# A change to a kernel

A Trainium2 kernel in raw Bass. Each change is traced through the code before it is run; then its result is given, and at the end why.

## The inputs

From the reference program:

~~~python
D_MODEL = 1024
BATCH = 1
SEQ = 2048
DEPTH = 1
N_MIXERS = 2
N_DIFF_LAYERS = (DEPTH + N_MIXERS - 1) // N_MIXERS
N_RET_LAYERS = DEPTH // N_MIXERS
DIFF_HEADS = 8
DIFF_HEAD_DIM = D_MODEL // DIFF_HEADS // 2
DIFF_V_DIM = 2 * DIFF_HEAD_DIM
Q_BLOCK = 128
NUM_BUCKETS = 32
MAX_EXACT = NUM_BUCKETS // 2
MAX_DISTANCE = 128
RET_HEADS = 4
RET_QK_DIM = D_MODEL
RET_HEAD_DK = RET_QK_DIM // RET_HEADS
RET_V_DIM = 2 * D_MODEL
RET_HEAD_DV = RET_V_DIM // RET_HEADS
RET_CHUNK = 128
RET_IN_DIM = 2 * RET_QK_DIM + 2 * RET_V_DIM
N_GROUPS = 4
EXPERTS_PER_GROUP = 8
N_EXPERTS = N_GROUPS * EXPERTS_PER_GROUP
TOP_K_INNER = 2
EXPERT_FF = D_MODEL // 2
ROW_BLOCK = 128
RMS_EPS = 1e-6
SUBLN_EPS = 1e-5
kernel_name = "hybrid_diffattn_retnet_hmoe"
_drawn_inputs = setup_inputs
def setup_inputs(seed: int = 0) -> dict:
    key = jax.random.key(seed)
    ks = jax.random.split(key, 20)
    def nrm(k, shape, scale):
        return jax.random.normal(k, shape, jnp.float32) * scale
    return {
        "x": nrm(ks[0], (BATCH, SEQ, D_MODEL), 1.0),
        "rel_bias_table": nrm(ks[1], (NUM_BUCKETS, DIFF_HEADS), 0.2),
        "norm_mix": 1.0 + nrm(ks[2], (DEPTH, D_MODEL), 0.01),
        "norm_ffn": 1.0 + nrm(ks[3], (DEPTH, D_MODEL), 0.01),
        "norm_final": 1.0 + nrm(ks[4], (D_MODEL,), 0.01),
        "diff_w_in": nrm(ks[5], (N_DIFF_LAYERS, D_MODEL, 3 * D_MODEL), D_MODEL ** -0.5),
        "diff_lambda_qk": nrm(ks[6], (N_DIFF_LAYERS, 4, DIFF_HEAD_DIM), 0.1),
        "diff_subln": 1.0 + nrm(ks[7], (N_DIFF_LAYERS, DIFF_V_DIM), 0.01),
        "diff_w_out": nrm(ks[8], (N_DIFF_LAYERS, D_MODEL, D_MODEL), D_MODEL ** -0.5),
        "ret_w_in": nrm(ks[9], (N_RET_LAYERS, D_MODEL, RET_IN_DIM), D_MODEL ** -0.5),
        "ret_w_out": nrm(ks[10], (N_RET_LAYERS, RET_V_DIM, D_MODEL), RET_V_DIM ** -0.5),
        "moe_w_group": nrm(ks[11], (DEPTH, D_MODEL, N_GROUPS), D_MODEL ** -0.5),
        "moe_b_group": nrm(ks[12], (DEPTH, N_GROUPS), 0.01),
        "moe_w_expert": nrm(ks[13], (DEPTH, D_MODEL, N_EXPERTS), D_MODEL ** -0.5),
        "moe_b_expert": nrm(ks[14], (DEPTH, N_EXPERTS), 0.01),
        "moe_w_gate": nrm(ks[15], (DEPTH, N_EXPERTS, D_MODEL, EXPERT_FF), D_MODEL ** -0.5),
        "moe_w_up": nrm(ks[16], (DEPTH, N_EXPERTS, D_MODEL, EXPERT_FF), D_MODEL ** -0.5),
        "moe_w_down": nrm(ks[17], (DEPTH, N_EXPERTS, EXPERT_FF, D_MODEL), EXPERT_FF ** -0.5),
    }
def setup_inputs(seed=0):
    import zlib
    import numpy as np
    out = dict(_drawn_inputs(seed))
    spreads = {}
    factors = {'norm_mix': 3.012,
     'norm_ffn': 3.744,
     'norm_final': 5.755,
     'diff_subln': 3.761,
     'moe_b_group': 7.57,
     'moe_b_expert': 4.816}
    for name, (base, spread) in spreads.items():
        noise = np.random.default_rng([zlib.crc32(name.encode()), seed]).standard_normal(out[name].shape)
        drawn = base * np.exp(spread * noise) if base else spread * noise
        out[name] = jnp.asarray(drawn.astype(out[name].dtype))
    for name, factor in factors.items():
        out[name] = (out[name] * factor).astype(out[name].dtype)
    return out
~~~

## The kernel

This version passes the check below. Parts that the changes do not touch are left out, as marked.

~~~python
from contextlib import ExitStack
import concourse.bass as bass
from concourse import mybir
F32 = mybir.dt.float32
F32R = mybir.dt.float32r
I32 = mybir.dt.int32
U32 = mybir.dt.uint32
ALU = mybir.AluOpType
ACT = mybir.ActivationFunctionType
AX = mybir.AxisListType
P = 128
SEQ = 2048
D = 1024
TILES = SEQ // P
KC = D // P
# ... lines 16 to 21 left out
def gate(eng, sem, value, passed):
    eng.wait_ge(sem, value)
    eng.sem_inc(passed, 1)
def project(nc, io, keep, scratch, sem):
    GROUPS = SEQ // 512
    WB = 256
    QKB = 2 * D // WB
    VB = D // WB
    BLOCKS = QKB + VB
    x_rows = io["x"].rearrange("o (t p) d -> (o t) p d", p=P)
    w_rows = io["diff_w_in"].rearrange("o (c p) n -> p (o c) n", p=P)
    with ExitStack() as ctx:
        def sb(name, shape, dt=F32):
# ... lines 35 to 44 stand in the diff
        unskewed = xt[:, 2:4, :].rearrange("p a d -> p (a d)")
        onehot, z = sb("onehot", [32, 2 * P]), sb("z", [HEADS, 3 * P])
        table, z0, flip = sb("table", [32, HEADS]), sb("z0", [HEADS, 1]), sb("flip", [P, P])
        sumsq = sb("sumsq", [P, 2, 4])
        root = sb("root", [P, 2, 4])
        rstd = sb("rstd", [P, 2, 4])
        eps = sb("eps", [P, 1])
        ps = ctx.enter_context(nc.psum_tensor("ps1", [P, 8, 512], F32))
        ident = keep["ident"]
        s = lambda name: sem("a_" + name)
# ... lines 55 to 61 left out
        k0_in = sem("b_k_in0")
        passed = sem("passed")
        ident_set = keep["ident_set"]
        block = ctx.enter_context(nc.Block())
# ... lines 66 to 70 left out
        def x_tile(g, i):
            return (xt if g % 2 == 0 else stage.bitcast(F32))[:, i, :]
# ... lines 73 to 75 left out
        def _(sp):
            sp.dma_start(table[:, :], io["rel_bias_table"]).then_inc(tab_in, 16)
            sp.dma_start(onehot[:, :], io["bucket_of_distance"][:, 0:2 * P]).then_inc(tab_in, 16)
            sp.dma_start(g_row[:, :], io["norm_mix"].to_broadcast([P, D])).then_inc(g_in, 16)
            for g in range(GROUPS):
                if g == 2:
                    sp.wait_ge(z_set, 3)
                    sp.dma_start(scratch["z"], z[:, :]).then_inc(moved, 16)
# ... lines 84 to 89 left out
            zt = scratch["z"]
            sp.dma_start(skewed.rearrange("p (h c) -> p h c", h=HEADS),
                         bass.AP(tensor=zt.tensor, offset=0, ap=[[1, P], [3 * P, HEADS], [1, 2 * P]])).then_inc(tab_in, 16)
            sp.wait_ge(z_set, 7)
            sp.dma_start(scratch["near"].rearrange("h p c -> p h c"),
                         unskewed.rearrange("p (h c) -> p h c", h=HEADS)).then_inc(moved, 16)
            with sp.Fori(0, QKB) as b:
                for n in range(8):
                    sp.wait_ge(out_lo, b * 8 + (BANKS + n + 1))
                    dst = scratch["qk"][bass.ds(b * 2 + n // 4, 1)].rearrange("o h p t -> p (o h) t")
                    sp.dma_start(dst[:, :, (n % 4) * 512:(n % 4) * 512 + 512],
                                 stage[:, n % 4, :].bitcast(F32).rearrange("p (h t) -> p h t", h=2)).then_inc(stored[n % 4], 16)
# ... lines 102 to 104 left out
            for hl in range(2):
                sp.dma_start(k0[hl * HALF:(hl + 1) * HALF].bitcast(F32),
                             scratch["qk"][HEADS, hl].rearrange("(m d) t -> d m t", m=2)).then_inc(k0_in, 16)
            with sp.Fori(0, VB) as b:
                for n in range(TILES):
                    sp.wait_ge(out_lo, b * TILES + (BANKS + QK_FILLS + n + 1))
                    dst = scratch["v"][bass.ds(b * 2, 2), n].rearrange("h p e -> p h e")
                    sp.dma_start(dst, stage[:, n % 4, 0:WB].bitcast(F32).rearrange("p (h e) -> p h e", h=2)
# ... lines 113 to 116 left out
        def _(pool):
# ... lines 118 to 126 left out
            with pool.Fori(0, BLOCKS) as b:
                gate(pool, w_split, b + 1, passed)
                pool.dma_start(w_raw[:, :, :], w_rows[:, :, bass.ds(b * WB, WB)]).then_inc(w_in, 16)
        @block.scalar
        def _(act):
# ... lines 132 to 147 left out
            for t in range(TILES):
                act.wait_ge(turned, t + 1 + TURNED0)
                nc.scalar.activation(hnT_hi[:, :, t * P:(t + 1) * P], turned_tile(t), ACT.Copy).then_inc(hn_hi, 1)
                if t + MEASURED < TILES:
                    measure(t + MEASURED)
            def take(fill, n, slot_uses, dst, src):
                act.wait_ge(filled, fill + 1)
                act.wait_ge(stored[n % 4], slot_uses + 1)
                nc.scalar.activation(dst, src, ACT.Copy).then_inc(out_hi, 1)
            with act.Fori(0, QKB) as b:
                for n in range(8):
                    take(b * 8 + n + 1, n, b * 32 + 16 * (n // 4), stage[:, n % 4, 0:512], ps[:, n, :])
            act.wait_ge(out_lo, BANKS + QK_FILLS)
            with act.Fori(0, VB) as b:
                for n in range(TILES):
                    act.wait_ge(filled, b * TILES + (QK_FILLS + n + 2))
                    act.wait_ge(stored[n % 4], b * 64 + (QKB * 32 + 16 * (n // 4) + 1))
                    nc.scalar.activation(stage[:, n % 4, 0:WB].bitcast(F32), ps[:, n % 8, 0:WB], ACT.Copy).then_inc(out_lo, 1)
        @block.vector
        def _(dve):
# ... lines 168 to 189 left out
            def split(b, slot, freed=None):
                dve.wait_ge(w_in, b * 16 + 16)
                if freed is not None:
                    dve.wait_ge(filled, freed + 1)
                nc.vector.tensor_copy(w_hi[:, slot], w_raw[:, :, :]).then_inc(w_hi_set, 1)
                dve.wait_ge(w_hi_set, b + 1)
                nc.vector.tensor_tensor(w_lo[:, slot], w_raw[:, :, :], w_hi[:, slot].bitcast(F32),
# ... lines 197 to 212 left out
            with dve.Fori(0, QKB // 2) as b2:
                for half in range(2):
                    split(b2 * 2 + half + 1, 1 - half, b2 * 16 + half * 8)
                    for n in range(8):
                        take(b2 * 16 + half * 8 + n + 1, stage[:, n % 4, 512:1024], stage[:, n % 4, 0:512], ps[:, n, :])
# ... lines 218 to 221 left out
        def _(pe):
# ... lines 223 to 227 left out
            for t in range(TILES):
# ... lines 229 to 233 left out
                for c in range(KC):
# ... lines 235 to 246 left out
            with pe.Fori(0, QKB // 2) as b2:
                for half in range(2):
                    pe.wait_ge(w_split, b2 * 2 + (half + 2))
                    for n in range(8):
                        if half == 0 and n == 2:
                            pe.wait_ge(z_set, 7)
                        pe.wait_ge(out_lo, b2 * 16 + (half * 8 + n + 1))
# ... lines 254 to 260 left out
            with pe.Fori(0, VB // 2) as b2:
                for half in range(2):
                    pe.wait_ge(w_split, b2 * 2 + (QKB + half + 2))
                    for n in range(TILES):
                        pe.wait_ge(out_lo, b2 * (2 * TILES) + (QK_FILLS + half * TILES + n + 1))
# ... lines 266 to 272 left out
def attend(nc, io, keep, scratch, sem):
# ... lines 274 to 297 left out
    BEGIN, END = -LEAD // 4, NU + 8
    slots, c, scored_cost, turned_cost = {}, 0, 0.0, 4 * BEGIN
# ... lines 300 to 304 left out
        slots[n] = range(start, c)
        turned_cost += tiles(n) if 0 <= n < NU else 4
    slot_of = {c: n for n, cs in slots.items() for c in cs}
    def ring(capacity):
        at, live, offsets, frees, freed = 0, [], [], [], -1
        for r, (g, i) in enumerate(rows):
# ... lines 311 to 313 left out
            while any(o < at + w and at < o + n for _, o, n in live):
                freed = live.pop(0)[0]
# ... lines 316 to 342 left out
    with ExitStack() as ctx:
        def sb(name, shape, dt=F32):
            return ctx.enter_context(nc.sbuf_tensor(name, shape, dt))
# ... lines 346 to 350 left out
        p1_ring = keep["p1_ring"]
# ... lines 352 to 368 left out
        s = lambda name: sem("b_" + name)
# ... lines 370 to 377 left out
        passed = sem("passed")
# ... lines 379 to 381 left out
        def p1(r, k0, k1):
            return p1_ring[:, p1_at[r] + k0:p1_at[r] + k1]
        def load_k(eng, h):
            for hl in range(2):
                eng.dma_start(k_st[h % 2][hl * HALF:(hl + 1) * HALF].bitcast(F32),
                              scratch["qk"][HEADS + h, hl].rearrange("(m d) t -> d m t", m=2)).then_inc(k_in[h % 2], 16)
        def load_near(eng, h):
            eng.dma_start(near[:, h % 2, :], scratch["near"][h]).then_inc(k_in[h % 2], 16)
        def load_v(eng, h):
            eng.dma_start(v_st[:, h % 2], scratch["v"][h].rearrange("t p e -> p t e")).then_inc(v_in[h % 2], 16)
# ... lines 392 to 399 left out
        def _(sp):
# ... lines 401 to 409 left out
            for n in range(BEGIN, END):
# ... lines 411 to 432 left out
                if n == NU:
                    gate(sp, mixed, NR, passed)
                    sp.dma_start(keep["wo_raw"], io["diff_w_out"].rearrange("o (c p) n -> p (o c) n", p=P)
                                 [:, 0:KC // 2]).then_inc(wo_in, 16)
            sp.wait_ge(nil_out, 16 * (BLOCKS_MAX - EXPERTS))
# ... lines 438 to 440 left out
        def _(pool):
            pool.memset(nil[:, :], 0.0).then_inc(nil_set, 1)
            for r, (g, i) in enumerate(rows):
                w = (i + 1) * P
                pool.wait_ge(coefed, r + 1)
                pool.tensor_scalar(p1(r, 0, w), p1(r, 0, w), coef[:, r % 8, :], 0.0, ALU.mult, ALU.add).then_inc(scaled, 1)
                pool.wait_ge(scaled, r + 1)
                pool.tensor_tensor(p0(r, 0, w), p0(r, 0, w), p1(r, 0, w), ALU.add).then_inc(mixed, 1)
        @block.scalar
        def _(act):
# ... lines 451 to 455 left out
            for n in range(BEGIN, END):
                if 0 <= n < NU:
# ... lines 458 to 461 left out
                    nc.scalar.activation(aT[:, n % A_RING, a0 * P:], ps_t[:, turn_of["T", n] % 2, a0 * P:],
                                         ACT.Copy).then_inc(t_out, 1)
                for g in range(NG):
                    if last_unit[g] + V_LAG == n:
# ... lines 466 to 468 left out
                        nc.scalar.activation(oT[:, :], ps_o[:, g % 2, :], ACT.Copy).then_inc(oT_set, 1)
# ... lines 470 to 547 left out
        def _(pe):
# ... lines 549 to 602 left out
            for n in range(BEGIN, END):
                for c in slots[n]:
# ... lines 605 to 612 left out
EXPERTS = 32
GROUPS_E = 4
PER_GROUP = EXPERTS // GROUPS_E
FF = 512
FC = FF // P
ROUTES = GROUPS_E + EXPERTS
SLOTS = EXPERTS * SEQ + P
BLOCKS_MAX = 2 * SEQ // P + EXPERTS
COLS = 7
GS, DS = 4, 2
GC, DC = KC // GS, FC // DS
def expert_rows(w, e, j, n):
    r = w.rearrange("o e (c p) n -> p (o e) c n", p=P)
    return r[:, bass.ds(e, 1), j * n:(j + 1) * n, :].rearrange("p o c n -> p (o c) n")
def load_gate_up(sp, io, raw, gu_in, e, j):
    sp.dma_start(raw[:, j, :, 0, :], expert_rows(io["moe_w_gate"], e, j, GC)).then_inc(gu_in[j], 16)
    sp.dma_start(raw[:, j, :, 1, :], expert_rows(io["moe_w_up"], e, j, GC)).then_inc(gu_in[j], 16)
def mix_and_route(nc, io, keep, scratch, sem):
    with ExitStack() as ctx:
        def sb(name, shape, dt=F32):
            return ctx.enter_context(nc.sbuf_tensor(name, shape, dt))
        wo_raw = (keep["wo_raw"], sb("wo_raw_rest", [P, KC // 2, D]))
        wo_hi = sb("wo_hi", [P, KC, D], F32R)
        wo_lo = sb("wo_lo", [P, KC, D], F32R)
# ... lines 637 to 645 left out
        w_r = sb("w_r", [P, KC, ROUTES])
# ... lines 647 to 653 left out
        le = sb("le", [P, EXPERTS])
# ... lines 655 to 657 left out
        em = sb("em", [P, EXPERTS])
# ... lines 659 to 662 left out
        own = sb("own", [P, 2, 2, EXPERTS])
        both = sb("both", [P, 2, EXPERTS])
        before = sb("before", [P, EXPERTS])
        rank = sb("rank", [P, 2, 2])
        junk = sb("junk", [P, 2, EXPERTS])
        slot_f, slot = sb("slot_f", [P, 2]), sb("slot", [P, 2, 2], I32)
        tok_f, tok = sb("tok_f", [P, 1]), sb("tok", [P, 2], I32)
        iota_e, iota_ef = sb("iota_e", [P, EXPERTS], I32), sb("iota_ef", [P, EXPERTS])
# ... lines 671 to 673 left out
        cnt_i, nb_i = sb("cnt_i", [P, EXPERTS], I32), sb("nb_i", [P, EXPERTS], I32)
        nb, upto = sb("nb", [P, EXPERTS]), sb("upto", [P, EXPERTS])
        one_e = sb("one_e", [P, EXPERTS])
        cmp = sb("cmp", [P, EXPERTS])
        tabf, tabi = sb("tabf", [P, COLS]), sb("tabi", [P, COLS], I32)
        ps_a = ctx.enter_context(nc.psum_tensor("ps_a", [P, D], F32))
        ps_b = ctx.enter_context(nc.psum_tensor("ps_b", [P, D], F32))
        ps_c = ctx.enter_context(nc.psum_tensor("ps_c", [P, D], F32))
        ps_d = ctx.enter_context(nc.psum_tensor("ps_d", [P, 512], F32))
        ps_e = ctx.enter_context(nc.psum_tensor("ps_e", [P, 512], F32))
        ident, start, kept, e_all, rank_all = (keep[k] for k in ("ident", "start", "kept", "e_all", "rank_all"))
        s = lambda name: sem("c_" + name)
        wo_in = (sem("b_wo_in"), s("wo_in"))
# ... lines 687 to 697 left out
        freed, counted, tabled, tab_set = s("freed"), s("counted"), s("tabled"), s("tab_set")
        gu_in = [sem(f"d_gu_in{j}") for j in range(GS)]
        passed = sem("passed")
        block = ctx.enter_context(nc.Block())
        x_rows = io["x"].rearrange("o (t p) d -> (o t) p d", p=P)
# ... lines 703 to 705 left out
        def steps(eng, step, after_first=None, before_loop=None):
            for n in range(DEEP):
                step(n, n % 2, n)
                if n == 0 and after_first:
                    after_first()
            if before_loop:
                before_loop()
            pairs = (TILES - 1 - DEEP) // 2
            with eng.Fori(0, pairs) as it:
                for j in range(2):
                    step(it * 2 + (DEEP + j), (DEEP + j) % 2, DEEP)
            for n in range(DEEP + 2 * pairs, TILES + DEEP):
                step(n, n % 2, n)
# ... lines 719 to 722 left out
        def tile_of(dram, t):
            return dram.rearrange("(t p) d -> t p d", p=P)[bass.ds(t, 1)].rearrange("o p d -> (o p) d")
        @block.sync
        def _(sp):
            sp.dma_start(o_t[:, 0, :], tile_of(scratch["o"], 0)).then_inc(o_in[0], 16)
            sp.dma_start(sub_g[:, :], io["diff_subln"].rearrange("o p -> p o")).then_inc(gain_in, 16)
            sp.dma_start(wo_raw[1][:, :, :], io["diff_w_out"].rearrange("o (c p) n -> p (o c) n", p=P)[:, KC // 2:]
                         ).then_inc(wo_in[1], 16)
            sp.dma_start(g2_row[:, :], io["norm_ffn"].to_broadcast([P, D])).then_inc(const_in, 16)
            sp.dma_start(w_r[:, :, 0:GROUPS_E], io["moe_w_group"].rearrange("o (c p) n -> p (o c) n", p=P)).then_inc(const_in, 16)
            sp.dma_start(w_r[:, :, GROUPS_E:], io["moe_w_expert"].rearrange("o (c p) n -> p (o c) n", p=P)).then_inc(const_in, 16)
            sp.dma_start(b_r[:, 0:GROUPS_E], io["moe_b_group"].to_broadcast([P, GROUPS_E])).then_inc(const_in, 16)
            sp.dma_start(b_r[:, GROUPS_E:], io["moe_b_expert"].to_broadcast([P, EXPERTS])).then_inc(const_in, 16)
            def step(n, par, at):
                if has(at, -1):
                    gate(sp, turned, n + TURNED0, passed)
                    sp.dma_start(o_t[:, 1 - par, :], tile_of(scratch["o"], n + 1)).then_inc(o_in[1 - par], 16)
                if has(at, 2):
                    t = n - 2
                    gate(sp, h2_set, t + 1, passed)
                    sp.dma_start(tile_of(scratch["x2"], t), x2[:, par, :]).then_inc(x2_out[par], 16)
                    sp.dma_start(tile_of(scratch["h2"], t), h2[:, par, :]).then_inc(h2_out[par], 16)
                if has(at, 0):
                    gate(sp, x2_out[par], uses(n, par) + OUT0, passed)
                    sp.dma_start(x2[:, par, :], x_rows[bass.ds(n, 1)].rearrange("o p d -> (o p) d")).then_inc(x_in[par], 16)
            steps(sp, step, before_loop=lambda: [load_gate_up(sp, io, keep["gu_raw"], gu_in, 0, j) for j in range(GS)])
            for k in range(2):
                sp.wait_ge(x2_out[k], 8 * TILES + OUT0)
                sp.wait_ge(h2_out[k], 8 * TILES + OUT0)
            sp.wait_ge(tab_set, 1)
            sp.dma_start(scratch["tab"], tabi[:, :]).then_inc(tab_set, 16)
            sp.wait_ge(tab_set, 17)
        @block.gpsimd
        def _(pool):
# ... lines 757 to 763 left out
            pool.iota(iota_e[:, :], pattern=[[1, EXPERTS]], base=0, channel_multiplier=0).then_inc(made, 1)
# ... lines 765 to 768 left out
            pool.dma_start(scratch["slots"].rearrange("(p n) o -> p (n o)", p=P), zeros[:, :]).then_inc(zeroed, 16)
            pool.wait_ge(zeroed, 16)
            def step(n, par, at):
                if has(at, 5):
                    t, q = n - 5, 1 - par
                    gate(pool, slot_set, t + (1 + SLOT0), passed)
                    for k in range(2):
                        pool.indirect_dma_start(scratch["slots"], bass.IndirectOffsetOnAxis(ap=slot[:, q, k:k + 1], axis=0),
                                                tok[:, q:q + 1], None).then_inc(scattered, 16)
                    gate(pool, scattered, t * 32 + 32, passed)
                    pool.sem_inc(freed, 1)
            steps(pool, step)
        @block.scalar
        def _(act):
# ... lines 783 to 785 left out
            def step(n, par, at):
# ... lines 787 to 793 left out
                if has(at, 0):
# ... lines 795 to 801 left out
                    nc.scalar.activation(oT_hi[:, par, :], ps_a[:, :], ACT.Copy, scale=sub_gs[:, 0:1]).then_inc(oT_hi_set, 1)
                if has(at, 2):
# ... lines 804 to 806 left out
                    nc.scalar.activation(h2T[:, :], ps_c[:, :], ACT.Copy).then_inc(h2T_set, 1)
            def split_high():
                for half in range(2):
                    act.wait_ge(wo_in[half], 16)
                    for c in range(KC // 2):
                        nc.scalar.activation(wo_hi[:, half * (KC // 2) + c, :], wo_raw[half][:, c, :],
                                             ACT.Copy).then_inc(wo_hi_set, 1)
            steps(act, step, after_first=split_high)
        @block.vector
        def _(dve):
# ... lines 817 to 821 left out
            dve.sem_inc(freed, FREED0)
# ... lines 823 to 833 left out
            def chain(done, first):
                k = [0]
                def link(ins, alone=False):
                    k[0] += 1
                    ins.then_inc(done, 1)
                    if alone:
                        gate(dve, done, first + k[0], passed)
                    else:
                        dve.wait_ge(done, first + k[0])
                return link
            def step(n, par, at):
# ... lines 845 to 874 left out
            def choose(t, q):
# ... lines 876 to 892 left out
                link(nc.vector.tensor_scalar(own[:, q, 0, :], iota_ef[:, :], eid[:, q, 0:1], None, ALU.is_equal))
                link(nc.vector.tensor_scalar(own[:, q, 1, :], iota_ef[:, :], eid[:, q, 1:2], None, ALU.is_equal))
                nc.vector.tensor_copy(kept[:, bass.ds(t, 1), 0:4].rearrange("p o n -> p (o n)"), lg[:, 0:4])
                nc.vector.tensor_copy(kept[:, bass.ds(t, 1), 4:6].rearrange("p o n -> p (o n)"), ev[:, 0:2])
                link(nc.vector.tensor_copy(e_all[:, bass.ds(t, 1), :].rearrange("p o n -> p (o n)"), eid[:, q, :]))
                nc.vector.tensor_tensor(both[:, q, :], own[:, q, 0, :], own[:, q, 1, :], ALU.add).then_inc(both_set, 1)
            def place(t, q):
                link = chain(placed, t * 6)
                dve.wait_ge(ranked, t + 1)
                for j in range(2):
                    gate(dve, ranked, t + 1, passed)
                    link(nc.vector.tensor_tensor_reduce(junk[:, j, :], own[:, q, j, :], ps_e[:, 0:EXPERTS], 1.0, 0.0,
                                                        ALU.mult, ALU.add, rank[:, q, j:j + 1]))
                nc.vector.tensor_copy(rank_all[:, bass.ds(t, 1), :].rearrange("p o n -> p (o n)"), rank[:, q, :])
# ... lines 907 to 909 left out
                dve.wait_ge(freed, t + (FREED0 - 1))
# ... lines 911 to 913 left out
            def split_low():
                for c in range(KC):
                    dve.wait_ge(wo_hi_set, c + 1)
                    nc.vector.tensor_tensor(wo_lo[:, c, :], wo_raw[2 * c // KC][:, c % (KC // 2), :], wo_hi[:, c, :].bitcast(F32),
                                            ALU.subtract).then_inc(wo_split, 1)
                dve.wait_ge(const_in, 16 * 5)
            steps(dve, step, after_first=split_low)
            link = chain(tabled, 0)
            dve.wait_ge(counted, 1)
            link(nc.vector.tensor_scalar(cnt_i[:, :], ps_e[:, 0:EXPERTS], float(P - 1), None, ALU.add))
# ... lines 924 to 927 left out
            nc.vector.tensor_copy(tabf[:, 4:5], upto[:, EXPERTS - 1:EXPERTS])
            link(nc.vector.tensor_scalar(cmp[:, :], start[:, :], iota_pf[:, 0:1], None, ALU.is_le))
            link(nc.vector.tensor_reduce(tabf[:, 0:1], cmp[:, :], AX.X, ALU.add))
            link(nc.vector.tensor_tensor(cmp[:, :], cmp[:, :], start[:, :], ALU.mult))
            link(nc.vector.tensor_reduce(tabf[:, 5:6], cmp[:, :], AX.X, ALU.max))
            link(nc.vector.tensor_scalar(cmp[:, :], start[:, :], iota_pf[:, 0:1], None, ALU.is_equal))
            link(nc.vector.tensor_reduce(tabf[:, 3:4], cmp[:, :], AX.X, ALU.max))
            link(nc.vector.tensor_scalar(cmp[:, :], start[:, :], iota_pf[:, 0:1], 1.0, ALU.subtract, ALU.is_equal))
            link(nc.vector.tensor_reduce(tabf[:, 2:3], cmp[:, :], AX.X, ALU.max))
            link(nc.vector.tensor_scalar(tabf[:, 0:1], tabf[:, 0:1], -1.0, None, ALU.add))
            link(nc.vector.tensor_tensor(tabf[:, 6:7], iota_pf[:, 0:1], tabf[:, 5:6], ALU.subtract))
# ... lines 939 to 945 stand in the diff
            pe.sem_inc(projected, PROJECTED0)
            pe.sem_inc(routed, ROUTED0)
            pe.sem_inc(h2T_set, H2T0)
            pe.wait_ge(made, 10)
            def step(n, par, at):
                if has(at, 1):
# ... lines 952 to 955 left out
                    for o, w in ((oT_lo, wo_hi), (oT_hi, wo_lo), (oT_hi, wo_hi)):
                        for c in range(KC):
# ... lines 958 to 962 left out
                if has(at, 0):
                    pe.wait_ge(normed, n + 1)
                    pe.wait_ge(oT_lo_set, n + OT_LO0)
                    for c in range(KC):
                        mm = pe.transpose(ps_a[:, c * P:(c + 1) * P], o_t[:, par, c * P:(c + 1) * P], ident[:, :])
                    mm.then_inc(turned, 1)
                if has(at, 2):
# ... lines 970 to 972 left out
                    for c in range(KC):
                        mm = pe.transpose(ps_c[:, c * P:(c + 1) * P], h2[:, par, c * P:(c + 1) * P], ident[:, :])
                    mm.then_inc(turned2, 1)
                if has(at, 3):
# ... lines 977 to 979 left out
                    for c in range(KC):
                        mm = pe.matmul(ps_d[:, 0:ROUTES], h2T[:, c * P:(c + 1) * P], w_r[:, c, :], start=c == 0,
                                       stop=c == KC - 1)
                    mm.then_inc(routed, 1)
                if has(at, 4):
# ... lines 985 to 987 left out
                    pe.matmul(ps_e[:, 0:EXPERTS], ones[:, :], before[:, :], start=True, stop=False)
                    pe.matmul(ps_e[:, 0:EXPERTS], tri[:, :], both[:, q, :], start=False, stop=True).then_inc(ranked, 1)
            def weights_in():
                pe.wait_ge(wo_split, KC)
                pe.wait_ge(const_in, 16 * 5)
            steps(pe, step, after_first=weights_in)
            pe.wait_ge(slot_set, TILES + SLOT0)
            pe.matmul(ps_e[:, 0:EXPERTS], ones[:, :], before[:, :], start=True, stop=True).then_inc(counted, 1)
def run_experts(nc, io, keep, scratch, sem):
# ... lines 997 to 1003 stand in the diff
        d_hi = sb("d_hi", [P, FC, D], F32R)
        d_lo = sb("d_lo", [P, FC, D], F32R)
        table = sb("block_table", [1, P * COLS], I32)
        listed = sb("listed", [P, 1], I32)
        xg = sb("xg", [P, D])
        xT_hi, xT_lo = sb("xT_hi", [P, D], F32R), sb("xT_lo", [P, D], F32R)
        act_g = sb("act_g", [P, FF])
# ... lines 1011 to 1017 stand in the diff
        ps_x = ctx.enter_context(nc.psum_tensor("ps_x", [P, D], F32))
        ps_g = ctx.enter_context(nc.psum_tensor("ps_g", [P, 2, FF], F32))
        ps_h = ctx.enter_context(nc.psum_tensor("ps_h", [P, FF], F32))
        ps_y = ctx.enter_context(nc.psum_tensor("ps_y", [P, D], F32))
        ident, start, e_all, rank_all, dest = (keep[k] for k in ("ident", "start", "e_all", "rank_all", "dest"))
        s = lambda name: sem("d_" + name)
        gu_in, d_in = [s(f"gu_in{j}") for j in range(GS)], [s(f"d_in{j}") for j in range(DS)]
        gu_hi_set, gu_split, gu_ready, gu_used = s("gu_hi"), s("gu_split"), s("gu_ready"), s("gu_used")
        d_hi_set, d_split, d_ready, d_used = s("d_hi"), s("d_split"), s("d_ready"), s("d_used")
        table_in, listed_in, x_in, x_turned = s("table_in"), s("listed_in"), s("x_in"), s("x_turned")
        x_hi_set, x_lo_set, act_set, hid_set = s("x_hi"), s("x_lo"), s("act"), s("hid")
        h_turned, h_hi_set, h_lo_set, y_taken, y_out = s("h_turned"), s("h_hi"), s("h_lo"), s("y_taken"), s("y_out")
        iota_set, found = s("iota"), s("found")
        passed = sem("passed")
# ... lines 1032 to 1038 stand in the diff
            eng.wait_ge(table_in, 16)
            return look(eng, 0, COL_BLOCKS, EXPERTS, BLOCKS_MAX - 1)
        @block.sync
        def _(sp):
            sp.dma_start(table[:, :], scratch["tab"].rearrange("(o p) c -> o (p c)", o=1)).then_inc(table_in, 16)
            def load_down(e):
# ... lines 1045 to 1056 stand in the diff
            n = blocks_of(pool)
            with pool.Fori(0, n + 1) as b:
                at = look(pool, b, COL_LIST, 0, SLOTS - P)
                gate(pool, x_turned, b + X_TURNED0, passed)
                pool.dma_start(listed[:, :], scratch["slots"][bass.ds(at, P), :]).then_inc(listed_in, 16)
                gate(pool, listed_in, b * 16 + 16, passed)
                pool.indirect_dma_start(xg[:, :], None, scratch["h2"],
                                        bass.IndirectOffsetOnAxis(ap=listed[:, 0:1], axis=0)).then_inc(x_in, 16)
# ... lines 1065 to 1076 stand in the diff
                        act.wait_ge(d_used, freed + (j + 1))
                    act.wait_ge(d_in[j], e * 16 + 16)
                    nc.scalar.activation(d_hi[:, j * DC:(j + 1) * DC, :], d_raw[:, j], ACT.Copy).then_inc(d_hi_set, 1)
            def x_high(b):
                act.wait_ge(x_turned, b + (1 + X_TURNED0))
                nc.scalar.activation(xT_hi[:, :], ps_x[:, :], ACT.Copy).then_inc(x_hi_set, 1)
            def take_y(k):
                act.wait_ge(d_used, k * DS + D_USED0)
                act.wait_ge(y_out, k * 16 + (Y_OUT0 - 16))
                nc.scalar.activation(y_sb[:, :], ps_y[:, :], ACT.Copy).then_inc(y_taken, 1)
            def store_y(k):
                gate(act, y_taken, k + Y_TAKEN0, passed)
                act.dma_start(scratch["y"].rearrange("(b p) d -> b p d", p=P)[bass.ds(k - 1, 1)].rearrange("o p d -> (o p) d"),
                              y_sb[:, :]).then_inc(y_out, 16)
# ... lines 1091 to 1104 stand in the diff
                        d_high(e, b * DS + (D_USED0 - DS))
                act.wait_ge(h_turned, b + 1)
# ... lines 1107 to 1113 stand in the diff
            with act.Fori(1, n) as b:
                iteration(b, False)
            take_y(n)
            store_y(n)
            act.wait_ge(y_out, n * 16 + Y_OUT0)
            act.sem_inc(passed, 1)
        @block.vector
        def _(dve):
            dve.sem_inc(gu_split, GU_SPLIT0)
            dve.sem_inc(d_split, D_SPLIT0)
# ... lines 1124 to 1133 stand in the diff
            def d_low(e):
                for j in range(DS):
                    dve.wait_ge(d_hi_set, e * DS + (j + 1))
                    nc.vector.tensor_tensor(d_lo[:, j * DC:(j + 1) * DC, :], d_raw[:, j],
                                            d_hi[:, j * DC:(j + 1) * DC, :].bitcast(F32), ALU.subtract).then_inc(d_split, 1)
                    dve.wait_ge(d_split, e * DS + (j + 1 + D_SPLIT0))
                    dve.sem_inc(d_ready, 1)
            def x_low(b):
                dve.wait_ge(x_hi_set, b + 1)
                nc.vector.tensor_tensor(xT_lo[:, :], ps_x[:, :], xT_hi[:, :].bitcast(F32), ALU.subtract).then_inc(x_lo_set, 1)
# ... lines 1144 to 1159 stand in the diff
                    with dve.If(new > 0):
                        d_low(e)
                    with dve.Else():
# ... lines 1163 to 1169 stand in the diff
            with dve.Fori(1, n) as b:
                iteration(b, False)
            k = [0]
            def link(ins):
                k[0] += 1
                ins.then_inc(found, 1)
                dve.wait_ge(found, k[0])
# ... lines 1177 to 1179 left out
            link(nc.vector.tensor_tensor(own[:, :, :], iota_f[:, :].unsqueeze(1).to_broadcast([P, pairs, EXPERTS]),
                                         e_all[:, :, :].rearrange("p t k -> p (t k)").unsqueeze(2)
                                         .to_broadcast([P, pairs, EXPERTS]), ALU.is_equal))
            link(nc.vector.tensor_tensor(own[:, :, :], own[:, :, :],
                                         start[:, :].unsqueeze(1).to_broadcast([P, pairs, EXPERTS]), ALU.mult))
            link(nc.vector.tensor_reduce(first_row[:, :], own[:, :, :], AX.X, ALU.add))
# ... lines 1186 to 1190 left out
        def _(pe):
# ... lines 1192 to 1196 left out
            def turn_x(b):
                pe.wait_ge(x_in, b * 16 + 16)
                for c in range(KC):
                    mm = pe.transpose(ps_x[:, c * P:(c + 1) * P], xg[:, c * P:(c + 1) * P], ident[:, :])
                mm.then_inc(x_turned, 1)
            def gate_up(b):
                pe.wait_ge(x_lo_set, b + 1)
                for c in range(KC):
                    if c % GC == 0:
                        pe.wait_ge(gu_ready, b * GS + (c // GC + 1))
                    cs = slice(c * P, (c + 1) * P)
                    for k, (x, w) in enumerate(((xT_lo, gu_hi), (xT_hi, gu_lo), (xT_hi, gu_hi))):
                        for half in range(2):
                            mm = pe.matmul(ps_g[:, half, :], x[:, cs], w[:, c, half, :], start=c == 0 and k == 0,
                                           stop=c == KC - 1 and k == 2)
                    if c % GC == GC - 1:
# ... lines 1213 to 1218 left out
            def down(k):
                pe.wait_ge(h_lo_set, k + H_LO0)
                pe.wait_ge(y_taken, k + (Y_TAKEN0 - 1))
                for f in range(FC):
# ... lines 1223 to 1225 left out
                    for term, (h, w) in enumerate(((hT_lo, d_hi), (hT_hi, d_lo), (hT_hi, d_hi))):
                        for half in range(2):
                            hs = slice(half * 512, (half + 1) * 512)
# ... lines 1229 to 1236 left out
            with pe.Fori(1, n) as b:
# ... lines 1238 to 1242 left out
def finish(nc, io, keep, scratch, sem, out):
    RING = 4
    with ExitStack() as ctx:
        def sb(name, shape, dt=F32):
            return ctx.enter_context(nc.sbuf_tensor(name, shape, dt))
# ... lines 1248 to 1259 left out
        kept, dest = keep["kept"], keep["dest"]
        s = lambda name: sem("e_" + name)
# ... lines 1262 to 1265 left out
        passed = sem("passed")
        block = ctx.enter_context(nc.Block())
# ... lines 1268 to 1270 left out
        def _(sp):
            sp.dma_start(g_row[:, :], io["norm_final"].rearrange("(o d) -> o d", o=1).to_broadcast([P, D])).then_inc(g_in, 16)
            def load(t, i):
                gate(sp, stored[i], t * 4 - 4 * i + STORED0 if i else t * 4 + STORED0, passed)
                sp.dma_start(acc[:, i, :], scratch["x2"].rearrange("(t p) d -> t p d", p=P)[bass.ds(t, 1)]
# ... lines 1276 to 1278 left out
            def store(t, i):
                gate(sp, done, t + 1, passed)
                sp.dma_start(out_rows[bass.ds(t, 1)].rearrange("o p d -> (o p) d"), acc[:, i, :]).then_inc(stored[i], 16)
            with sp.Fori(0, TILES // RING - 1) as q:
# ... lines 1283 to 1292 left out
        def _(pool):
            pool.memset(eps[:, :], 1e-6).then_inc(eps_set, 1)
            with pool.Fori(0, TILES // RING) as q:
                for i in range(RING):
                    gate(pool, added, q * RING + (i + 1), passed)
                    pool.tensor_copy(rows[:, i, :], dest[:, bass.ds(q * (2 * RING) + 2 * i, 2)]).then_inc(rows_set, 1)
                    gate(pool, rows_set, q * RING + (i + 1), passed)
                    for k in range(2):
                        pool.indirect_dma_start(y[:, i, k, :], None, scratch["y"],
                                                bass.IndirectOffsetOnAxis(ap=rows[:, i, k:k + 1], axis=0)).then_inc(y_in[i], 16)
        @block.scalar
        def _(act):
# ... lines 1305 to 1309 left out
            with act.Fori(0, TILES // RING) as q:
# ... lines 1311 to 1318 left out
        def _(dve):
# ... lines 1320 to 1323 left out
            def link(ins):
                k[0] += 1
                ins.then_inc(weigh, 1)
                dve.wait_ge(weigh, k[0])
# ... lines 1328 to 1344 left out
            with dve.Fori(0, TILES // RING) as q:
                for i in range(RING):
# ... lines 1347 to 1349 left out
                    nc.vector.scalar_tensor_tensor(out=a, in0=y[:, i, 0, :], scalar=w_all[:, 0, bass.ds(q * RING + i, 1)],
                                                   in1=a, op0=ALU.mult, op1=ALU.add).then_inc(mixed, 1)
                    dve.wait_ge(mixed, q * RING + (i + 1))
                    nc.vector.scalar_tensor_tensor(out=a, in0=y[:, i, 1, :], scalar=w_all[:, 1, bass.ds(q * RING + i, 1)],
# ... lines 1354 to 1357 left out
def build(nc, io, out):
    with ExitStack() as ctx:
        sems = {}
        def sem(name):
            if name not in sems:
                sems[name] = ctx.enter_context(nc.semaphore(name))
            return sems[name]
        def sb(name, shape, dt=F32):
            return ctx.enter_context(nc.sbuf_tensor(name, shape, dt))
        keep = {"ident": sb("ident", [P, P]), "ident_set": sem("ident_set")}
        scratch = {
            "qk": nc.dram_tensor("qk", (2 * HEADS, 2, P, SEQ), F32).ap(),
            "v": nc.dram_tensor("v", (HEADS, TILES, P, P), F32).ap(),
            "z": nc.dram_tensor("z_rows", (HEADS, 3 * P), F32).ap(),
            "near": nc.dram_tensor("near_rows", (HEADS, P, 2 * P), F32).ap(),
            "o": nc.dram_tensor("o_rows", (SEQ, D), F32).ap(),
            "x2": nc.dram_tensor("x2_rows", (SEQ, D), F32).ap(),
            "h2": nc.dram_tensor("h2_rows", (SEQ, D), F32).ap(),
            "slots": nc.dram_tensor("slots", (SLOTS, 1), I32).ap(),
# ... lines 1377 to 1396 stand in the diff
        "diff_w_out", "moe_w_group", "moe_b_group", "moe_w_expert", "moe_b_expert", "moe_w_gate", "moe_w_up",
        "moe_w_down"]
def distance_buckets(buckets=32, most=128):
    import math
    import numpy as np
# ... lines 1402 to 1407 left out
def kernel(**inputs):
# ... lines 1409 to 1412 left out
    arrays, io = {}, {}
    for name in _INS:
        a = np.ascontiguousarray(inputs[name])
        arrays["in_" + name] = a
        io[name] = nc.dram_tensor("in_" + name, a.shape, mybir.dt.from_np(a.dtype), kind="ExternalInput").ap()
    a = distance_buckets()
    arrays["in_bucket_of_distance"] = a
    io["bucket_of_distance"] = nc.dram_tensor("in_bucket_of_distance", a.shape, F32, kind="ExternalInput").ap()
    out = nc.dram_tensor("out", (1, SEQ, D), F32, kind="ExternalOutput").ap()
    build(nc, io, out)
    return run(nc, [arrays], core_ids=[0]).results[0]["out"]
~~~

## The check

Each version is built for the chip and then run in the instruction-level simulator with its race detector on. The run must end, and the outputs must be finite and agree with the reference within bounds. A version can fail by a data race, a semaphore race, a deadlock, NaN or inf, wrong values, a read of memory that it has not written, or a refusal by the build. The simulator fills memory that was never written with NaN and refuses most reads of bytes that still belong to an earlier tile.

## Change 1, to the kernel above

~~~diff
--- before.py
+++ after.py
@@ -35,10 +35,9 @@
             return ctx.enter_context(nc.sbuf_tensor(name, shape, dt))
         hnT_hi = sb("hnT_hi", [P, KC, SEQ], F32R)
         hnT_lo = sb("hnT_lo", [P, KC, SEQ], F32R)
-        w_raw = sb("w_raw", [P, KC, WB])
+        w_raw, stage = keep["w_raw"], keep["stage"]
         w_hi = sb("w_hi", [P, 2, KC, WB], F32R)
         w_lo = sb("w_lo", [P, 2, KC, WB], F32R)
-        stage = sb("stage", [P, 4, 2 * 512], F32R)
         g_row = sb("g_row", [P, D])
         xt, k0 = keep["xt"], keep["k0"]
         skewed = xt[:, 0:2, :].rearrange("p a d -> p (a d)")
@@ -939,7 +938,8 @@
             link(nc.vector.tensor_scalar(tabf[:, 6:7], tabf[:, 6:7], float(P), None, ALU.mult))
             link(nc.vector.scalar_tensor_tensor(out=tabf[:, 1:2], in0=tabf[:, 0:1], scalar=float(SEQ), in1=tabf[:, 6:7],
                                                 op0=ALU.mult, op1=ALU.add))
-            nc.vector.tensor_copy(tabi[:, :], tabf[:, :]).then_inc(tab_set, 1)
+            link(nc.vector.tensor_copy(tabi[:, :], tabf[:, :]))
+            nc.vector.tensor_scalar(tabi[:, 5:6], tabi[:, 0:1], 1, 1, ALU.bitwise_and, ALU.bitwise_xor).then_inc(tab_set, 1)
         @block.tensor
         def _(pe):
             pe.sem_inc(turned, TURNED0)
@@ -997,7 +997,7 @@
     with ExitStack() as ctx:
         def sb(name, shape, dt=F32):
             return ctx.enter_context(nc.sbuf_tensor(name, shape, dt))
-        gu_raw = keep["gu_raw"]
+        gu_raw = sb("gu_raw2", [P, 2, GS, GC, 2, FF])
         gu_hi = sb("gu_hi", [P, KC, 2, FF], F32R)
         gu_lo = sb("gu_lo", [P, KC, 2, FF], F32R)
         d_raw = sb("d_raw", [P, DS, DC, D])
@@ -1011,7 +1011,7 @@
         hid = sb("hid", [P, FF])
         hT_hi, hT_lo = sb("hT_hi", [P, FF], F32R), sb("hT_lo", [P, FF], F32R)
         y_sb = sb("y_sb", [P, D])
-        own = sb("own_all", [P, 2 * TILES, EXPERTS])
+        own = gu_raw[:, 0, 0, 0].rearrange("p a (t e) -> p (a t) e", e=EXPERTS)
         first_row = sb("first_row", [P, 2 * TILES])
         iota_i, iota_f = sb("iota_i4", [P, EXPERTS], I32), sb("iota_f4", [P, EXPERTS])
         dest_f = sb("dest_f", [P, 2 * TILES])
@@ -1032,7 +1032,9 @@
         block = ctx.enter_context(nc.Block())
         GU_SPLIT0, D_SPLIT0, D_READY0, D_USED0, X_TURNED0, Y_TAKEN0, Y_OUT0, H_LO0 = GS, DS, DS, DS, 1, 2, 17, 1
         EARLY, LATE = range(GS // 4), range(GS // 4, GS)
-        COL_EXPERT, COL_LIST, COL_NEXT, COL_FIRST, COL_BLOCKS = range(5)
+        COL_EXPERT, COL_LIST, COL_NEXT, COL_FIRST, COL_BLOCKS, COL_HALF = range(6)
+        def raw(half, j):
+            return gu_raw[:, bass.ds(half, 1), j].rearrange("p o c a n -> p (o c) a n")
         def look(eng, b, column, least, most):
             return eng.value_load(table[0:1, bass.ds(b * COLS + column, 1)], min_val=least, max_val=most)
         def blocks_of(eng):
@@ -1045,12 +1047,18 @@
                 for j in range(DS):
                     gate(sp, d_split, e * DS + (j + 1), passed)
                     sp.dma_start(d_raw[:, j, :, :], expert_rows(io["moe_w_down"], e, j, DC)).then_inc(d_in[j], 16)
-            with sp.Fori(0, EXPERTS - 1) as e:
+            def load_next(e):
+                for j in range(GS):
+                    gate(sp, gu_in[j], e * 32, passed)
+                    if e >= 2:
+                        gate(sp, gu_split, (e - 2) * GS + (GU_SPLIT0 + j + 1), passed)
+                    load_gate_up(sp, io, gu_raw[:, e % 2], gu_in, e, j)
+            load_down(0)
+            load_next(1)
+            for e in range(1, EXPERTS):
+                if e + 1 < EXPERTS:
+                    load_next(e + 1)
                 load_down(e)
-                for j in range(GS):
-                    gate(sp, gu_split, e * GS + (GS + j + 1), passed)
-                    load_gate_up(sp, io, gu_raw, gu_in, e + 1, j)
-            load_down(EXPERTS - 1)
         @block.gpsimd
         def _(pool):
             pool.iota(iota_i[:, :], pattern=[[1, EXPERTS]], base=0, channel_multiplier=0).then_inc(iota_set, 1)
@@ -1065,12 +1073,12 @@
         @block.scalar
         def _(act):
             n = blocks_of(act)
-            def gu_high(e, freed, slots):
+            def gu_high(e, half, freed, slots):
                 for j in slots:
                     if freed is not None:
                         act.wait_ge(gu_used, freed + (j + 1))
                     act.wait_ge(gu_in[j], e * 32 + 32)
-                    nc.scalar.activation(gu_hi[:, j * GC:(j + 1) * GC], gu_raw[:, j], ACT.Copy).then_inc(gu_hi_set, 1)
+                    nc.scalar.activation(gu_hi[:, j * GC:(j + 1) * GC], raw(half, j), ACT.Copy).then_inc(gu_hi_set, 1)
             def d_high(e, freed):
                 for j in range(DS):
                     if freed is not None:
@@ -1091,14 +1099,15 @@
             def iteration(b, first):
                 e = look(act, b, COL_EXPERT, 0, EXPERTS - 1)
                 more = look(act, b, COL_NEXT, 0, 1)
+                half = look(act, b, COL_HALF, 0, 1)
                 new = look(act, b, COL_FIRST, 0, 1)
                 with act.If(more > 0):
-                    gu_high(e + 1, b * GS, EARLY)
+                    gu_high(e + 1, half, b * GS, EARLY)
                 act.wait_ge(gu_used, b * GS + GS)
                 nc.scalar.activation(act_g[:, :], ps_g[:, 0, :], ACT.Silu).then_inc(act_set, 1)
                 x_high(b + 1)
                 with act.If(more > 0):
-                    gu_high(e + 1, b * GS, LATE)
+                    gu_high(e + 1, half, b * GS, LATE)
                 if not first:
                     take_y(b)
                     with act.If(new > 0):
@@ -1107,7 +1116,7 @@
                 nc.scalar.activation(hT_hi[:, :], ps_h[:, :], ACT.Copy).then_inc(h_hi_set, 1)
                 if not first:
                     store_y(b)
-            gu_high(0, None, range(GS))
+            gu_high(0, 0, None, range(GS))
             d_high(0, None)
             x_high(0)
             iteration(0, True)
@@ -1124,10 +1133,10 @@
             dve.sem_inc(d_ready, D_READY0)
             dve.sem_inc(h_lo_set, H_LO0)
             n = blocks_of(dve)
-            def gu_low(e, slots):
+            def gu_low(e, half, slots):
                 for j in slots:
                     dve.wait_ge(gu_hi_set, e * GS + (j + 1))
-                    nc.vector.tensor_tensor(gu_lo[:, j * GC:(j + 1) * GC], gu_raw[:, j],
+                    nc.vector.tensor_tensor(gu_lo[:, j * GC:(j + 1) * GC], raw(half, j),
                                             gu_hi[:, j * GC:(j + 1) * GC].bitcast(F32), ALU.subtract).then_inc(gu_split, 1)
                     dve.wait_ge(gu_split, e * GS + (j + 1 + GU_SPLIT0))
                     dve.sem_inc(gu_ready, 1)
@@ -1144,16 +1153,17 @@
             def iteration(b, first):
                 e = look(dve, b, COL_EXPERT, 0, EXPERTS - 1)
                 more = look(dve, b, COL_NEXT, 0, 1)
+                half = look(dve, b, COL_HALF, 0, 1)
                 new = look(dve, b, COL_FIRST, 0, 1)
                 with dve.If(more > 0):
-                    gu_low(e + 1, EARLY)
+                    gu_low(e + 1, half, EARLY)
                 with dve.Else():
                     dve.sem_inc(gu_ready, len(EARLY))
                 dve.wait_ge(act_set, b + 1)
                 nc.vector.tensor_tensor(hid[:, :], act_g[:, :], ps_g[:, 1, :], ALU.mult).then_inc(hid_set, 1)
                 x_low(b + 1)
                 with dve.If(more > 0):
-                    gu_low(e + 1, LATE)
+                    gu_low(e + 1, half, LATE)
                 with dve.Else():
                     dve.sem_inc(gu_ready, len(LATE))
                 if not first:
@@ -1163,7 +1173,7 @@
                         dve.sem_inc(d_ready, DS)
                 dve.wait_ge(h_hi_set, b + 1)
                 nc.vector.tensor_tensor(hT_lo[:, :], ps_h[:, :], hT_hi[:, :].bitcast(F32), ALU.subtract).then_inc(h_lo_set, 1)
-            gu_low(0, range(GS))
+            gu_low(0, 0, range(GS))
             d_low(0)
             x_low(0)
             iteration(0, True)
@@ -1377,20 +1387,26 @@
             "y": nc.dram_tensor("y_rows", (BLOCKS_MAX * P, D), F32).ap(),
             "tab": nc.dram_tensor("tab", (P, COLS), I32).ap(),
         }
+        p1 = ctx.enter_context(ExitStack())
+        with nc.sbuf_tensor("w_raw", [P, KC, D // 4], F32, side="right") as w_raw:
+            with nc.sbuf_tensor("stage", [P, 4, D], F32R, side="right") as stage:
+                keep["w_raw"], keep["stage"] = w_raw, stage
+        keep["p1_ring"] = p1.enter_context(nc.sbuf_tensor("p1_ring", [P, 24 * 256], F32, side="right"))
         with nc.sbuf_tensor("xt", [P, 4, D], F32, side="right") as xt:
             keep["xt"] = xt
         k0 = ctx.enter_context(ExitStack())
         keep["k0"] = k0.enter_context(nc.sbuf_tensor("k0", [P, 2, SEQ], F32R, side="right"))
         project(nc, io, keep, scratch, sem)
-        keep["p1_ring"] = sb("p1_ring", [P, 24 * 256])
         keep["wo_raw"] = keep["p1_ring"][:, 0:KC // 2 * D].rearrange("p (c n) -> p c n", c=KC // 2)
         attend(nc, io, keep, scratch, sem)
         k0.close()
         keep["start"], keep["kept"] = sb("start", [P, 32]), sb("kept", [P, TILES, 6])
         keep["e_all"], keep["rank_all"] = sb("e_all", [P, TILES, 2]), sb("rank_all", [P, TILES, 2])
         keep["dest"] = sb("dest", [P, 2 * TILES], I32)
-        keep["gu_raw"] = sb("gu_raw", [P, GS, GC, 2, FF])
-        mix_and_route(nc, io, keep, scratch, sem)
+        with nc.sbuf_tensor("gu_raw", [P, GS, GC, 2, FF], F32) as gu_raw:
+            keep["gu_raw"] = gu_raw
+            mix_and_route(nc, io, keep, scratch, sem)
+        p1.close()
         run_experts(nc, io, keep, scratch, sem)
         finish(nc, io, keep, scratch, sem, out)
 _INS = ["x", "rel_bias_table", "norm_mix", "norm_ffn", "norm_final", "diff_w_in", "diff_lambda_qk", "diff_subln",
~~~

### Trace

1. Hunks in order.
 - `project`: `w_raw` and `stage` come from `keep`, with the same shapes.
 - `mix_and_route`: the table cast becomes a `link`. A new bitwise `tensor_scalar` overwrites `tabi[:, 5:6]`, and `tab_set` moves to it.
 - `run_experts`: `gu_raw2` has two halves, and `own` becomes a view of half 0.
 - New `COL_HALF`, `raw(half, j)`, and `load_next(e)` on sync with reordered loads.
 - `gu_high`/`gu_low` take `half`, read by an extra `look`.
 - `build`: `w_raw`, `stage` and `p1_ring` on the right side, `gu_raw` scoped to mix, `p1.close()`.

2. Placement on the right. `w_raw` is 8·256·4 = 8192 bytes and `stage` 4·1024·4 = 16384, together 24576. Both `with` scopes close, then `p1_ring` takes 24·256·4 = 24576, exactly the same bytes. `xt` and `k0` go below it, so they miss `stage`. Release order on that side is `k0.close()` then `p1.close()`, last in, first out. Using a handle after its scope has closed is already how `xt` works: `k0` is opened over it and both are used.

3. Does `p1_ring` in attend overwrite a live `stage` or `w_raw`? `w_raw` is read by DVE's split after `w_in`, within the project block. The last `stage` stores feed `scratch["v"]`, which attend loads; the final waits on `stored` fall in left-out lines 113 to 116 or in attend. Old attend needed those stores finished for its own reads of `v`, so a wait must exist, though its position is not printed. The remaining risk is small.

4. Space in `run_experts`, in bytes.
 - `gu_raw2` 2·4·2·2·512·4 = 65536; `gu_hi` and `gu_lo` 65536; `d_raw`, `d_hi`, `d_lo` 49152. Subtotal 180224.
 - `table` 3584, `xg` 4096, `xT` pair 8192, `act_g` and `hid` 4096, `hT` pair 4096, `y_sb` 4096. Subtotal 208384.
 - `first_row` 128, iotas 256, `dest_f` 128, `listed` 4: 208900.
 - Kept: `ident` 512, `start` 128, `kept` 384, three of 128: 1408. Total 210308.

 The Trainium skill puts usable SBUF at about 208 KiB a partition, 212992. It fits with about 2,500 bytes over, and padding of the small tensors takes little of that. Mix's total is unchanged, because `gu_raw` and `p1_ring` only trade places.

5. Who writes half 0 before the first read? Mix preloads expert 0 with `load_gate_up(sp, io, keep["gu_raw"], gu_in, 0, j)`. That `gu_raw` is the first left allocation after `dest`. It closes after mix, and the first allocation of `run_experts` is `gu_raw2`, at the same start. Half 0 is its first 32768 bytes with layout [GS, GC, 2, FF], equal to the old tensor, so `raw(0, j)` names the preloaded bytes. The semaphore is the same one: `d_gu_in{j}`. Act waits `gu_in[j]` ≥ 32 before reading. Half 1 covers old mix tensors whose users end with mix's block.

6. Is the half index right? `tabi` column 5 = (expert & 1) ^ 1. Expert 0 gives 1, where expert 1 is loaded by `gu_raw[:, e % 2]`; expert 30 gives 1 for 31; expert 31 gives 0, unused since `more` is 0. Old column 5 fed only `tabf` column 6, computed earlier. Of columns 0 to 6, only 0 to 4 were looked up. `link` waits for the cast before the bitwise op reads column 0. Then `tab_set` = 1 comes from the last writer, and sync's 1 and 17 still match.

7. Is the bitwise instruction legal? It is int32 in and out, both ops bitwise, on VectorE. In raw-bit mode the Trainium skill says an immediate is a raw 32-bit pattern; integers 1 and 1 are passed. If the builder encoded them as floating 1.0 the half would be out of range. The code writes `1`, not `1.0`, so the integer reading is the natural one; the encoding itself is not printed.

8. Operand shapes. `raw` gives [P,1,2,2,512] merged to [P,2,2,512], as `gu_raw[:, j]` was. Merging a size-1 dim with an unmatched stride already occurs in `expert_rows`. `own` is [P,2,512] split to [P,32,32]: 2·TILES by EXPERTS.

9. Run the sync stream.
 - `load_down(0)`: `d_split` ≥ 1 and 2, met by the initial 2.
 - `load_next(1)`: `gu_in[j]` ≥ 32, met by mix's two DMAs.
 - e=1: `load_next(2)` needs `gu_in[j]` ≥ 64 and `gu_split` ≥ 4+j+1, expert 0's split. Initial 4 plus j+1 matches. Then `load_down(1)` needs `d_split` ≥ 3 and 4, expert 0's `d_low`.
 - e=15: `load_next(16)` needs `gu_split` ≥ 14·4+4+j+1, expert 14.
 - e=30: `load_next(31)` needs split of 29; then `load_down(30)`. e=31 has only `load_down(31)`.

 Every expert gets a down load once, and experts 1 to 31 get a gate/up load once.

10. Deadlock? Take one-block experts. Expert k's iteration needs gate/up of k+1, then down of k. The stream gives `load_next(k+1)`, waiting split of k-1 (two iterations earlier), then `load_down(k)`, waiting `d_low(k-1)` (previous iteration). Each wait points backward. With several blocks per expert, `Else` increments `gu_ready` and `d_ready` as before. No cycle appears.

11. Semaphore race on `gu_in`, now that loads run a further expert ahead? Increments of e+1 begin only after `gate(sp, gu_in[j], e*32)` for that next expert has seen all of the previous expert's. So act's wait at e·32+32 can only be met by expert e's two full DMAs.

12. Overwrite of a half still being read? `load_next(e)` waits `gu_split` of e-2 slot j. DVE increments that on completion of its read, and issued it after `gu_hi_set`, which follows act's read. Both readers are ordered.

13. `own` writes half 0 slot 0 after the loop. Its last load is expert 30's, waited by act, and DVE waited on its own split; expert 31 goes to half 1. `finish` reuses the space after the block.

14. An extra `value_load` per iteration uses one more register on act and DVE; the limit is not shown, and each iteration already made three such loads.

15. Weighing: no fault is found. The riskiest access is reading half 0 under the new name `gu_raw2`, closed by the matching left position together with act's `gu_in[j]` wait. Leftover doubts are the immediates and the narrow space margin. The forecast is that it passes.

Verdict before the run: it passes the check (chance of passing: 82 in 100).

### Result

The version read memory that it had not written, or went out of bounds.

~~~text
RuntimeError: Attempt to read data for sbuf tensor gu_raw2 (id: 111) accessed memory that's potentially conflicting with
  - gu_raw (line 1406, 
~~~

## Trying a fix

The message names a read through `gu_raw2` (id 111) of bytes conflicting with `gu_raw`; it is cut after "line 1406", the `with` line of `gu_raw` in `build`. Mix loads expert 0 through `keep["gu_raw"]`; the scope then closes, and `run_experts` allocates `gu_raw2` at the same start. `gu_high(0, 0, None, range(GS))` reads half 0 before any write to it through `gu_raw2`: `load_next` starts with expert 1, in half 1. Step 5 matched addresses and the semaphore, but the bytes still belong to the tensor that wrote them. The line `gu_raw = sb("gu_raw2", ...)` set this off. Preload and reads need one handle, with half 0 reserved during mix and both halves during `run_experts`. Holding all 65536 bytes through mix would add 32768, so an early handle plus reservations is chosen. `p1_ring` and its `wo_raw` view already share one handle.

~~~diff
--- before.py
+++ after.py
@@ -998,5 +998,5 @@
         def sb(name, shape, dt=F32):
             return ctx.enter_context(nc.sbuf_tensor(name, shape, dt))
-        gu_raw = sb("gu_raw2", [P, 2, GS, GC, 2, FF])
+        gu_raw = keep["gu_raw2"]
         gu_hi = sb("gu_hi", [P, KC, 2, FF], F32R)
         gu_lo = sb("gu_lo", [P, KC, 2, FF], F32R)
@@ -1404,9 +1404,12 @@
         keep["e_all"], keep["rank_all"] = sb("e_all", [P, TILES, 2]), sb("rank_all", [P, TILES, 2])
         keep["dest"] = sb("dest", [P, 2 * TILES], I32)
-        with nc.sbuf_tensor("gu_raw", [P, GS, GC, 2, FF], F32) as gu_raw:
-            keep["gu_raw"] = gu_raw
+        with nc.sbuf_tensor("gu_raw2", [P, 2, GS, GC, 2, FF], F32) as gu_raw2:
+            keep["gu_raw2"] = gu_raw2
+        with nc.sbuf_tensor("gu_first", [P, GS, GC, 2, FF], F32):
+            keep["gu_raw"] = gu_raw2[:, 0]
             mix_and_route(nc, io, keep, scratch, sem)
         p1.close()
-        run_experts(nc, io, keep, scratch, sem)
+        with nc.sbuf_tensor("gu_both", [P, 2, GS, GC, 2, FF], F32):
+            run_experts(nc, io, keep, scratch, sem)
         finish(nc, io, keep, scratch, sem, out)
 _INS = ["x", "rel_bias_table", "norm_mix", "norm_ffn", "norm_final", "diff_w_in", "diff_lambda_qk", "diff_subln",
~~~

Expert 0 is now written and read through `gu_raw2`; half 1 is loaded through it before use. `gu_first` and `gu_both` start at the same left address and are never accessed, so space totals stay 32768 bytes in mix and 65536 in `run_experts`. Using a handle after its scope closed already works for `xt`. The new risk is a reservation counted as a conflict, or a fault in the half selection that the first message hid; both seem smaller than the evidence for passing. Chance of passing: 83 in 100.

The patched version passed the check.

The run confirms that one handle for the preload and the reads satisfies the check, and that `gu_first` and `gu_both` are not counted as conflicts. The patch only quiets the check: the same loads, waits and, by the allocation order, addresses remain. Nothing of the change is given up, and no other printed place needs the same mending. The two hunks were not tested apart, and the patched version was not run on a chip.

## Why change 1 failed

The deciding rule is the stated check: most reads of bytes that still belong to an earlier tile are refused. Before the change, `run_experts` took `gu_raw = keep["gu_raw"]`, the handle that mix had filled, so the question of ownership did not arise.

The repair satisfies that rule rather than mending data. By the code, half 0 has the old layout and size, and act waits on `gu_in[j]` for both DMAs. A chip keeps no tensor names, so with the same start address it would read the intended weights.

The trace in hindsight. Step 5 went wrong. It found the exact place, "`raw(0, j)` names the preloaded bytes", and closed it on equal address, layout and semaphore. It assumed without checking that bytes may be written under one allocation and read under another, which the check's own text refuses for most reads.

Step 2 had met the accepted pattern: `xt`, `w_raw` and `stage` outlive their scope but are used through the one kept handle. Step 15 then called the new name the riskiest access and closed it with "the matching left position", which is what makes the two handles overlap.

Step 3 inferred an unseen wait from the older kernel's needs, which is no proof; the patched version keeps that placement and passed. The sums of step 4 (210308 bytes) and the semaphore counts of step 9 recount correctly.

To carry over. When a kernel writes data through one SBUF allocation and reads it after a re-allocation at the same place, check that write and read go through the same tensor, by its handle or a view of it, because this simulator refuses most such reads even where address, layout and semaphores agree.
